# A change to a kernel

A Trainium2 kernel in Tile. Each change is traced through the code before it is run; then its result is given, and at the end why.

## The inputs

From the reference program:

~~~python
D_MODEL = 1024
BATCH = 1
SEQ = 512
DEPTH = 1
CHUNK = 64
QBLK = 128
N_MIXERS = 4
N_MEM = 256
ATT_HEADS = 16
ATT_HD = D_MODEL // ATT_HEADS
ML_HEADS = 4
ML_DK = D_MODEL // 2 // ML_HEADS
ML_DV = D_MODEL // ML_HEADS
GLA_HEADS = 4
GLA_DK = D_MODEL // 2 // GLA_HEADS
GLA_DV = D_MODEL // GLA_HEADS
GLA_RANK = 16
GLA_TAU = 16.0
XA_HEADS = 4
XA_HD = D_MODEL // XA_HEADS
D_FF = 2816
CONV_W = 3
DN_ALPHA = (2.0 * DEPTH) ** 0.25
DN_BETA = (8.0 * DEPTH) ** -0.25
LN_EPS = 1e-5
RMS_EPS = 1e-6
FOX_F_BIAS = 2.0
ML_F_BIAS = 3.0
SB_IN = 3 * D_MODEL
FOX_IN = 3 * D_MODEL + ATT_HEADS
ML_WIDTHS = [ML_HEADS * ML_DK, ML_HEADS * ML_DK, ML_HEADS * ML_DV, ML_HEADS * ML_DV, ML_HEADS, ML_HEADS]
GLA_WIDTHS = [GLA_HEADS * GLA_DK, GLA_HEADS * GLA_DK, GLA_HEADS * GLA_DV, GLA_HEADS * GLA_DV, GLA_RANK]
F32 = jnp.float32
HEAD_A = 64
N_HEADS_A = 8
C_A = N_HEADS_A * HEAD_A
R_DECAY = 64
R_ICLR = 64
R_VRES = 32
GN_EPS = HEAD_A * 1e-5
C_B = 512
C_C = 512
N_POOL_GROUPS = 4
def setup_inputs(seed=0):
    out = dict(first_inputs(seed))
    for name, value in second_inputs(seed + 1).items():
        if name != "x":
            out[name + "_2"] = value
    return out
def setup_inputs(seed=0):
    import zlib
    import numpy as np
    out = dict(_drawn_inputs(seed))
    spreads = {}
    factors = {'ffn_conv_b': 4.148,
     'rwkv_w_up_2': 28.766,
     'rwkv_a0_2': 4.333,
     'rwkv_k_k_2': 13.595,
     'rwkv_gn_b_2': 7.606,
     'rwkv_k_a_2': 2.693}
    for name, (base, spread) in spreads.items():
        noise = np.random.default_rng([zlib.crc32(name.encode()), seed]).standard_normal(out[name].shape)
        drawn = base * np.exp(spread * noise) if base else spread * noise
        out[name] = __import__('jax').numpy.asarray(drawn.astype(out[name].dtype))
    for name, factor in factors.items():
        out[name] = (out[name] * factor).astype(out[name].dtype)
    return out
~~~

## The kernel

This version passes the check below. Parts that the changes do not touch are left out, as marked.

~~~python
import math
import functools
from contextlib import ExitStack
import concourse.bass as bass
import concourse.tile as tile
from concourse import mybir
from concourse._compat import with_exitstack
from concourse.masks import make_identity
F32 = mybir.dt.float32
F32R = mybir.dt.float32r
I32 = mybir.dt.int32
AF = mybir.ActivationFunctionType
ALU = mybir.AluOpType
PSUM = bass.MemoryType.PSUM
P = 128
S = 512
D = 1024
KC = D // P
NT = S // P
M = 256
HD = 64
CH = 64
NCH = S // CH
NPAIR = 8
FF = 2816
NF = FF // P
ALPHA = 2.0 ** 0.25
LN_EPS = 1e-5
RMS_EPS = 1e-6
MAGIC = 0x5F3759DF
COLS = {}
_at = 0
for _n, _w in (("ffw0", 2 * NF), ("ffw1", 2 * NF), ("ffw2", 2 * NF), ("ffb", 2 * NF), ("mu", 17), ("w0", 4), ("a0", 4),
               ("k_k", 4), ("k_a", 4), ("r_k", 4), ("gn_w", 4), ("gn_b", 4), ("cw0", 4), ("cw1", 4), ("cw2", 4),
               ("pool_scale", 4), ("inv", 16)):
    COLS[_n] = _at
    _at += _w
C0 = float(math.exp(-0.5))
GN_EPS = 64e-5
def f32(ap):
    return ap.bitcast(F32)
class Split:
    def __init__(self, hi, lo):
        self.hi, self.lo = hi, lo
WAIT = {
    "quant": 1550, "turn1": 9, "turn2": 6, "sn0": 1, "sn1": 4, "sn2": 3, "sn3": 3, "st0": 5, "st1": 4, "st2": 5, "st3": 4,
    "gate": 4, "p1": 2, "p2": 5, "p3": 4, "p4": 3, "ac": 2, "tk": 2, "inv": 1, "invn": 2, "pw0": 4, "pw1": 4,
    "pw2": 6, "pw3": 7, "mx": 4, "ysp": 1, "gl": 1, "xc": 10, "x1": 1, "x2": 2, "x3": 2, "so": 2, "mp": 2, "pp": 1,
    "ss": 2, "us": 3, "ye": 4, "yo": 3, "yt": 1, "at0": 1, "at1": 1, "at2": 1, "at3": 1, "at4": 1,
    "at5": 2, "mh0": 2, "mh1": 3, "mh2": 1, "mh3": 2, "mh4": 1, "mix": 2, "as7": 2, "qa": 1650, "as": 1,
}
@with_exitstack
def model_kernel(ctx: ExitStack, tc: tile.TileContext, a: dict, out: bass.AP, dbg: dict):
    nc = tc.nc
    stop = dbg.get("stop")
    V, G, A, T = nc.vector, nc.gpsimd, nc.scalar, nc.tensor
    ctx.enter_context(tc.manual_schedule())
    const = ctx.enter_context(tc.tile_pool(name="const", bufs=1))
    wp = ctx.enter_context(tc.tile_pool(name="wp", bufs=1))
    big = ctx.enter_context(tc.tile_pool(name="big", bufs=1))
    sm = ctx.enter_context(tc.tile_pool(name="sm", bufs=1))
    psp = ctx.enter_context(tc.tile_pool(name="psp", bufs=1, space=PSUM))
    ALLS = slice(None)
    tok = lambda t: slice(t * P, (t + 1) * P)
    rows = lambda c: slice(32 * c, 32 * c + 32)
    hrow = lambda e: slice(HD * e, HD * e + HD)
    c3 = lambda x: x.rearrange("p (c t) -> p c t", t=CH)
    def bank(tag, name, shape=None):
        return psp.tile(shape or [P, S], F32, tag=tag, bufs={"g": 3, "a": 2, "b": 2, "c": 1}[tag], name=name)
    def bigt(name, shape, dt=F32R):
        return big.tile(shape, dt, tag="B", bufs=5, name=name)
    def big_split(name, shape):
        return Split(bigt(name + "h", shape), bigt(name + "l", shape))
    def sub(s, *idx):
        return Split(s.hi[idx], s.lo[idx])
    units = []
    spare_units = set()
    loaded, conved, taken, ringed, freed = [0], [0], [0], [0], [0]
    raws, ready, spare = {}, {}, []
    RAW, CONV = 2, 4
    raw_of = [lambda: wp.tile([P, 1024], F32, tag="wr", bufs=RAW, name="wr")]
    ahead, lo_ring = [3], [V]
    def w_load():
        i = loaded[0]
        if i >= len(units) or i >= conved[0] + RAW * len(raw_of):
            return False
        raws[i] = raw_of[i % len(raw_of)]()
        u = units[i]
        nc.sync.dma_start(raws[i] if len(u.shape) == 2 else raws[i].rearrange("p (k m) -> p k m", m=M), u)
        loaded[0] += 1
        return True
    def w_conv():
        i = conved[0]
        if i >= loaded[0]:
            return False
        if i in spare_units:
            if not spare:
                return False
            w = spare.pop(0)
            lo_of = V
        elif ringed[0] >= freed[0] + CONV:
            return False
        else:
            w = Split(wp.tile([P, 1024], F32R, tag="wh", bufs=CONV, name="wh"),
                      wp.tile([P, 1024], F32R, tag="wl", bufs=CONV, name="wl"))
            ringed[0] += 1
            lo_of = lo_ring[0]
        raw = raws.pop(i)
        A.copy(w.hi, raw)
# ... lines 110 to 113 left out
    def w_take():
        i = taken[0]
        taken[0] += 1
        while i not in ready:
            w_load()
            if not w_conv():
                assert i in ready, "no room for the weights"
        return ready.pop(i)
    def w_done(n=1):
        freed[0] += n
    def pump():
        w_load()
        if conved[0] < taken[0] + ahead[0]:
            w_conv()
        w_load()
    def view(w, k, n):
        return Split(w.hi.rearrange("p (k n) -> p k n", k=k, n=n), w.lo.rearrange("p (k n) -> p k n", k=k, n=n))
    back = []
    clock = [0]
    wait = dict(WAIT, **dbg.get("wait", {}))
    quant = [wait["qa"]]
    def tick():
        for b in list(back):
            if b[1] > 0:
                b[1] -= 1
                continue
            try:
                b[1] = (next(b[0]) or 1) - 1
            except StopIteration:
                back.remove(b)
        pump()
    def drain():
        while back:
            tick()
    def until(done):
        while not done():
            tick()
    def beside(gen, wait=0):
        back.append([gen, wait])
    def together(*gens):
        left = [[g, 0] for g in gens]
        while left:
            for b in list(left):
                if b[1] > 0:
                    b[1] -= 1
                    continue
                try:
                    b[1] = (next(b[0]) or 1) - 1
                except StopIteration:
                    left.remove(b)
            if left:
                yield
    def mm(ps, l, r, start, stop):
        T.matmul(ps, l, r, start=start, stop=stop)
        clock[0] += max(r.shape[-1], 256) / 2.4
        if clock[0] >= quant[0]:
            clock[0] = 0
            return True
        return False
    def mm3(ps, pairs, start=True, stop=True, ticks=True):
        n = len(pairs)
        for z in range(3):
            for j, (l, r) in enumerate(pairs):
                due = mm(ps, (l.hi, l.hi, l.lo)[z], (r.hi, r.lo, r.hi)[z], start=start and z == 0 and j == 0,
                         stop=stop and z == 2 and j == n - 1)
                if due and ticks:
                    tick()
    def split_from(ps, hi, lo):
        A.copy(hi, ps)
        V.tensor_tensor(lo, ps, f32(hi), ALU.subtract)
    def split_to(x, hi, lo, eng=G):
        A.copy(hi, x)
        eng.tensor_tensor(lo, x, f32(hi), ALU.subtract)
        return Split(hi, lo)
    def gemm_T(ps, w, x, t0=0, t1=S):
        wv = view(w, KC, P)
        mm3(ps, [(sub(wv, ALLS, k), sub(x, ALLS, k, slice(t0, t1))) for k in range(KC)])
    def chunk(x, n=S, tag="g"):
        ps = bank(tag, "ps_chunk")
        gemm_T(ps[:, 0:n], w_take(), x, 0, n)
        w_done()
        return ps
    def chunks_by_halves(tags, x):
        pss = [bank(t, "ps_lead") for t in tags]
        ws = [w_take() for _ in tags]
        for ps, w in zip(pss, ws):
            gemm_T(ps[:, 0:256], w, x, 0, 256)
        def rest(ps, w):
            until(lambda: len(turned) == NT)
            gemm_T(ps[:, 256:S], w, x, 256, S)
            w_done()
            return ps
        return [functools.partial(rest, ps, w) for ps, w in zip(pss, ws)]
    def rsqrt(v, eps, fill=()):
        fill = list(fill)
        n = v.shape[1]
        new = lambda name: sm.tile([P, n], F32, tag=f"rs{n}", bufs=12, name=name)
        ve, nv, y, t = new("rs_v"), new("rs_n"), new("rs_y"), new("rs_t")
        V.tensor_scalar(ve, v, eps, None, ALU.add)
        V.tensor_scalar(nv, v, eps, -0.5, ALU.add, ALU.mult)
        V.tensor_scalar(y.bitcast(I32), ve.bitcast(I32), -0.5, float(MAGIC), ALU.mult, ALU.add)
        for _ in range(3):
            if n == 1:
                V.scalar_tensor_tensor(t, y, nv, y, ALU.mult, ALU.mult)
            else:
                V.tensor_tensor(t, y, y, ALU.mult)
                V.tensor_tensor(t, t, nv, ALU.mult)
            if fill:
                fill.pop(0)()
            V.scalar_tensor_tensor(y, t, 1.5, y, ALU.add, ALU.mult)
            if fill:
                fill.pop(0)()
        while fill:
            fill.pop(0)()
        return y
    def col(name, j=0, n=1):
        o = COLS[name] + j
        return colp[:, o:o + n]
    def row_param(make, src, name):
        t = make(name, [P, D])
        nc.sync.dma_start(t, src.partition_broadcast(P))
        return t
    parts = [(0, 14), (14, 22)]
    KEEP_AT = NF - 2
    POOLS = (3, 2, 1, 0)
    def rows_units(name, *steps):
        for n, cs in steps:
            for c in cs:
                if n:
                    spare_units.add(len(units))
                units.append(a[name][n, c])
    MEM_AT = 6
    for hp in range(NPAIR):
        if hp == MEM_AT:
            for u in range(2):
                spare_units.add(len(units))
                units.append(a["memT"][4 * u:4 * u + 4].rearrange("k p m -> p k m"))
        qk = [a["w_qk"][hp], a["w_qk"][NPAIR + hp]]
        v = lambda g: [a["w_v"][g, 0], a["w_v"][g, 1]]
        units += qk + v(0) if hp == 0 else qk + v((hp + 1) // 2) if hp % 2 and hp < 7 else qk
    units += [a["w_xk"][c] for c in range(8)]
    rows_units("w_o", (0, range(4)), (1, range(4)))
    units += [a["w_xv"][n, c] for n in range(2) for c in range(4)]
    units += [a["w_xq"][c] for c in range(8)]
    rows_units("w_xo", (0, range(3)), (1, range(3)), (0, [3]), (1, [3]))
    for f0, f1 in parts:
        for c in range(f0, f1):
            if c == KEEP_AT:
                rows_units("w_dn", (1, range(f0 // 2, f1 // 2)))
            units += [a["w_ff"][j] for j in (c, NF + c)]
        if f1 == NF:
            rows_units("w_dn", (0, range(f0 // 2, f1 // 2)))
        else:
            units += [a["w_dn"][n, c] for n in range(2) for c in range(f0 // 2, f1 // 2)]
    units += [a["w_in"][16]]
    units += [a["w_in"][4 * n + p] for p in (0, 1) for n in range(3)]
    units += [a["w_in"][c + i] for i in range(4) for c in (21, 25, 17, 29)]
    merge_units = lambda n: [u for d in range(0, 8, 2)
                             for u in (a["w_in"][41 + 8 * n + d], a["w_br"][n, d // 2], a["w_in"][42 + 8 * n + d])]
    units += merge_units(1)
    units += [a["w_in"][4 * n + p] for p in (2, 3) for n in range(3)]
    units += [a["w_in"][c + i] for i in POOLS for c in (33, 37)]
    units += [a["w_in"][12 + p] for p in (0, 1)]
    units += merge_units(2)
    units += [a["w_in"][12 + p] for p in (2, 3)]
    units += [a["w_in"][41 + d] for d in range(KC)] + [a["w_br"][0, d] for d in range(4)]
    rows_units("w_out", (1, range(4)), (0, range(4)))
    xT = big_split("xT", [P, KC, S])
    yT = big_split("yT", [P, NPAIR, S])
    x_raw = {}
    at_ctx = ExitStack()
    at = at_ctx.enter_context(tc.tile_pool(name="at", bufs=1))
    def att(tag, bufs, name, shape=None, dt=F32):
        return at.tile(shape or [P, S], dt, tag=tag, bufs=bufs, name=name)
    def load_x(k):
        x_raw[k] = att("w", 5, "xr")
        nc.sync.dma_start(x_raw[k], a["xT"][k])
    def conv_x(k):
        xr = x_raw.pop(k)
        A.copy(xT.hi[:, k], xr)
        V.tensor_tensor(xT.lo[:, k], xr, f32(xT.hi[:, k]), ALU.subtract)
    om = const.tile([P, 17], F32, name="om")
    oka = const.tile([P, 4], F32, name="oka")
    bd1 = const.tile([P, 2, HD], F32, name="bd1")
    bd1r = const.tile([P, 2, HD], F32R, name="bd1r")
    wup = const.tile([P, 512], F32, name="wup")
    def small_constants():
        V.tensor_scalar(om, col("mu", 0, 17), -1.0, 1.0, ALU.mult, ALU.add)
        V.tensor_scalar(oka, col("k_a", 0, 4), -1.0, 1.0, ALU.mult, ALU.add)
        nc.sync.dma_start(wup[0:64], a["w_up"])
        nc.sync.dma_start(wup[64:128], a["a_up"])
        G.memset(bd1, 0.0)
        for e in range(2):
            G.memset(bd1[hrow(e), e], 1.0)
        G.tensor_copy(bd1r, bd1)
    raw2 = [wp.tile([P, 1024], F32, tag="wr", bufs=RAW, name="wr") for _ in range(2)]
    first = [Split(wp.tile([P, 1024], F32R, tag="wh", bufs=CONV, name="wh"),
                   wp.tile([P, 1024], F32R, tag="wl", bufs=CONV, name="wl")) for _ in range(2)]
    def first_load(c, o):
        nc.sync.dma_start(raw2[c][:, o], units[c][:, o])
    def first_conv(c, o):
        A.copy(first[c].hi[:, o], raw2[c][:, o])
        V.tensor_tensor(first[c].lo[:, o], raw2[c][:, o], f32(first[c].hi[:, o]), ALU.subtract)
    FIRST = [(0, slice(0, 256)), 0, (1, slice(0, 256)), 1, (0, slice(256, 1024)), 2, (1, slice(256, 1024)), 3, 4, 5, 6, 7]
    order = [f for f in FIRST if f not in (5, 6, 7)]
    for f in order:
        load_x(f) if isinstance(f, int) else first_load(*f)
    for f in FIRST:
        if isinstance(f, int):
            conv_x(f)
            if f + 5 < KC:
                load_x(f + 5)
        else:
            first_conv(*f)
    for n in (loaded, conved, ringed):
        n[0] = 2
    ready.update(enumerate(first))
    colp = const.tile([P, a["cols"].shape[1]], F32, name="colp")
    nc.sync.dma_start(colp, a["cols"])
    ident = const.tile([P, P], F32, name="ident")
    make_identity(nc, ident)
    masks = at.tile([P, 3, S], F32, name="masks")
# ... lines 336 to 339 left out
    def qk_tile(name):
        return att("qk", 7, name, dt=F32R)
    k_lo = [at.tile([P, S], F32R, name=f"kl{e}") for e in range(2)]
    for e in range(2):
        A.mul(k_lo[e][hrow(1 - e)], masks[hrow(1 - e), 0], 0.0)
    def gemm_q(ps=None):
        if ps is None:
            ps = chunk(xT)
        q = [qk_tile("q") for _ in range(2)]
        for e in range(2):
            A.copy(q[e][hrow(e)], ps[hrow(e)])
        for e in range(2):
            own = hrow(e)
            V.tensor_tensor(q[e][hrow(1 - e)], ps[own], f32(q[e][own]), ALU.subtract)
        return q
    def gemm_k(ps=None):
        if ps is None:
            ps = chunk(xT)
        k = [Split(qk_tile("kh"), lo) for lo in k_lo]
        for o in range(2):
            for e in range(2):
                A.copy(k[e].hi[hrow((e + o) % 2)], ps[hrow(e)])
        for e in range(2):
            own = hrow(e)
            V.tensor_tensor(k[e].lo[own], ps[own], f32(k[e].hi[own]), ALU.subtract)
        return k
    vws = []
    def gemm_v(vs, t):
        if not vws:
            vws.extend(view(w_take(), 4, 256) for _ in range(2))
        ps = bank("g", "ps_v", [P, 2, 2, HD])
        mm3(ps.rearrange("p a b d -> p (a b d)"),
            [(sub(xT, ALLS, k, tok(t)), sub(vws[k // 4], ALLS, k % 4)) for k in range(KC)])
        if t == NT - 1:
            vws.clear()
            w_done(2)
        v = att("v", 8, "v", [P, 2, 4, HD], F32R)
        A.copy(v[:, :, 0::3, :], ps)
        V.tensor_tensor(v[:, :, 1:3, :], ps, f32(v[:, :, 0::3, :]), ALU.subtract)
        vs.append(v)
    def attention(hp, q, k, vs):
        w, wT = {}, {}
        def scores(ps, e, i, o):
            n = (i + 1) * P
            for z, part in enumerate((k[e].hi, k[e].lo)):
                T.matmul(ps[:, o:o + n], q[e][:, tok(i)], part[:, 0:n], start=z == 0, stop=z == 1)
        def weights_of(pss, m):
            keep = att("keep", 2, "keep")
            n = S // len(pss)
            for j, ps in enumerate(pss):
                A.activation(keep[:, j * n:(j + 1) * n], ps[:, 0:n], AF.Sigmoid, scale=-0.125)
            r = att("r", 2, "r")
            V.tensor_tensor_scan(r[:, ::-1], keep[:, ::-1], masks[:, m, ::-1], 1.0, ALU.mult, ALU.max)
            t = att("w", 5, "w")
            G.tensor_tensor(t[:, 0:S - 1], r[:, 1:S], r[:, 0:S - 1], ALU.subtract)
            zero = {0: t[:, 127:512:384], 1: t[:, 511:512], 2: t[:, 255:512:256]}[m]
            G.memset(zero, 0.0)
            return t
        def group(parts):
            ps = bank("b", "ps_t", [P, 4, P])
            s = Split(att("wth", 5, "wth", dt=F32R), att("wtl", 5, "wtl", dt=F32R))
            for n, (e, i, j) in enumerate(parts):
                src, o = w[e, i]
                T.transpose(ps[:, n], src[:, o + j * P:o + (j + 1) * P], ident)
                wT.setdefault((e, j), (s, n))
            split_from(ps.rearrange("p a b -> p (a b)"), s.hi, s.lo)
        pss = [bank("a", "ps_s") for _ in range(2)]
# ... lines 407 to 422 left out
        def values(e):
            ps = bank("ca"[e], "ps_o")
            for j in range(4):
                s, n = wT[e, j]
                wid = (4 - j) * P
                lhs = vs[j][:, hp % 2, 2 * e:2 * e + 2, :].rearrange("p a d -> p (a d)")
                for z, part in enumerate((s.hi, s.lo)):
                    T.matmul(ps[:, j * P:S], lhs, part[:, n * P:n * P + wid],
                             start=(j == 0 and z == 0), stop=(j == 3 and z == 1))
            own, oth = hrow(e), hrow(1 - e)
            A.copy(tmp[own], ps[oth])
            V.tensor_tensor(y[own], ps[own], tmp[own], ALU.add)
# ... lines 435 to 446 left out
        split_to(y, yT.hi[:, hp], yT.lo[:, hp])
    memT = bigt("memT", [P, 2, KC, M])
    memT = Split(memT[:, 0], memT[:, 1])
    for u in range(2):
        spare.append(Split(*[x[:, 4 * u:4 * u + 4].rearrange("p k m -> p (k m)") for x in (memT.hi, memT.lo)]))
    vs = {0: [], 1: [], 2: [], 3: []}
    for hp in range(NPAIR):
# ... lines 454 to 462 left out
        else:
            pss = [bank("g", "ps_chunk") for _ in range(2)]
            ws = [view(w_take(), KC, P) for _ in range(2)]
            for c in range(KC):
                for ps, w in zip(pss, ws):
                    mm3(ps, [(sub(w, ALLS, c), sub(xT, ALLS, c))], start=c == 0, stop=c == KC - 1)
            w_done(2)
            q, k = gemm_q(pss[0]), gemm_k(pss[1])
        if hp == 0:
# ... lines 472 to 479 left out
    small_constants()
    quant[0] = wait["quant"]
    kT = bigt("kT", [P, 2, KC, M])
    kT = Split(kT[:, 0], kT[:, 1])
    hres = bigt("hres", [P, NT, D], F32)
    for t in range(NT):
        nc.sync.dma_start(hres[:, t], a["x"][t])
    for c in range(KC):
        ps = chunk(memT, M)
        split_from(ps[:, 0:M], kT.hi[:, c], kT.lo[:, c])
    drain()
    def dump(tiles):
        for k, t in enumerate(tiles):
            nc.sync.dma_start(out[k], t)
    if stop == "y1":
# ... lines 495 to 502 left out
    def half(t, n):
        return hres[:, t, n * 512:(n + 1) * 512]
    def row_stats(t, n):
        if n == 0:
            stats[t] = sm.tile([P, 2, 6], F32, tag="bn", bufs=4, name="bn")
        V.bn_stats(stats[t][:, n], half(t, n))
    def add_residual(ps, t, n, scale=ALPHA):
        if scale is None:
            V.tensor_tensor(half(t, n), half(t, n), ps, ALU.add)
        else:
            V.scalar_tensor_tensor(half(t, n), half(t, n), scale, ps, ALU.mult, ALU.add)
    def moments(t):
        mv = sm.tile([P, 2], F32, tag="mv", bufs=4, name="mv")
        V.bn_aggr(mv, stats[t])
        return mv
    def layer_norm(pool, t, g, b):
        mv = moments(t)
        tmp = pool.tile([P, D], F32, tag="lnt", bufs=1, name="lnt")
        def centred(o):
            o = slice(o, o + 256)
            V.scalar_tensor_tensor(tmp[:, o], hres[:, t, o], mv[:, 0:1], g[:, o], ALU.subtract, ALU.mult)
        rs = rsqrt(mv[:, 1:2], LN_EPS, [functools.partial(centred, o) for o in range(0, D, 256)])
        for n in range(2):
            cs = slice(512 * n, 512 * n + 512)
            V.scalar_tensor_tensor(half(t, n), tmp[:, cs], rs, b[:, cs], ALU.mult, ALU.add)
    def to_T(src, hT, t, c, diag=None):
        ps = bank("b", "ps_hT", [P, 4, P])
        for k in range(4):
            s = src[:, (4 * c + k) * P:(4 * c + k + 1) * P]
            if diag is None:
                T.transpose(ps[:, k], s, ident)
            else:
                T.matmul(ps[:, k], s, diag, start=True, stop=True)
        d = (ALLS, slice(4 * c, 4 * c + 4), tok(t))
        split_from(ps, hT.hi[d], hT.lo[d])
    PLAN = [((0, 1), 0, 0, 8), ((0,), 1, 0, 8), ((1,), 1, 0, 8)] + [((t,), n, 0, 8) for t in (2, 3) for n in range(2)]
    PLAN2 = [((0, 1), 0, 0, 8), ((2,), 0, 0, 8)] + [((t,), 1, 0, 8) for t in range(3)] + [((3,), n, 0, 8) for n in range(2)]
    def gemm_rows(x, finish, room, plan=PLAN, kept=()):
        ws = {}
        if room:
            spare.extend(room)
            ahead[0] = 4
        else:
            ws.update(kept)
        pss = {}
        for step in plan:
            if callable(step):
                step()
                continue
            ts, n, k0, k1 = step
            for k in range(k0, k1):
                if (n, k // 2) not in ws:
                    ws[n, k // 2] = view(w_take(), 2, 512)
                for t in ts:
                    if k == 0:
                        pss[t, n] = bank("g", "ps_rows")
                    mm3(pss[t, n], [(sub(x(k), ALLS, tok(t)), sub(ws[n, k // 2], ALLS, k % 2))], start=k == 0, stop=k == 7)
                if k % 2 and n == 0 and ts[-1] == 3:
                    w_done()
            if k1 == 8:
                for t in ts:
                    finish(t, n, pss.pop((t, n)))
        ahead[0] = 3
    def run_ahead(room):
        spare.extend(room)
        ahead[0] = 8
    def kept_units():
        return {(1, k): view(w_take(), 2, 512) for k in range(4)}
    def spare_in(h, l):
        h, l = (x.rearrange("p a b -> p (a b)").rearrange("p (u n) -> p u n", n=1024) for x in (h, l))
        return [Split(h[:, i], l[:, i]) for i in range(4)]
    turned = set()
    def turn(src, hT, t, diag=None):
        for c in range(2):
            to_T(src, hT(), t, c, diag)
            if c == 0:
                yield
        turned.add(t)
    xa_ctx = ExitStack()
    xa = xa_ctx.enter_context(tc.tile_pool(name="xa", bufs=1))
    def four(name, shape, dt=F32):
        return xa.tile(shape, dt, tag="four", bufs=2, name=name)
    gb1, gb = [], []
    xa_big = lambda name: xa.tile([P, KC, S], F32R, tag="hT", bufs=2, name=name)
    hT = Split(xa_big("h1Th"), xa_big("h1Tl"))
    def finish_norm(pool, gb, hT, turn_wait):
        def finish(t, n, ps):
            add_residual(ps, t, n)
            row_stats(t, n)
            if n == 1:
                layer_norm(pool, t, *gb)
                beside(turn(hres[:, t], hT, t), wait[turn_wait])
        return finish
    def eight(name, shape):
        return xa.tile(shape, F32R, tag="eight", bufs=2, name=name)
    gemm_rows(lambda k: sub(yT, ALLS, k), finish_norm(xa, gb1, lambda: hT, "turn1"),
              spare_in(eight("wxh", [P, 8, 512]), eight("wxl", [P, 8, 512])),
              PLAN2[:2] + [lambda: gb1.extend(row_param(four, a[n][0], n) for n in ("ln_g", "ln_b"))] + PLAN2[2:])
    vm = eight("vm", [P, 2, 2, D])
    vm = Split(vm[:, 0], vm[:, 1])
    for n in range(2):
        pss = [bank(t, "ps_v2") for t in ("gg", "gc")[n]]
        for k in range(KC):
# ... lines 606 to 609 left out
            if k % 2:
                w_done()
        for m in range(2):
            d = (ALLS, m, slice(n * 512, (n + 1) * 512))
# ... lines 614 to 620 left out
    def memory_head(h):
        pT = Split(four("pTh", [P, 2, S], F32R), four("pTl", [P, 2, S], F32R))
        prs = []
        for t0 in (0, 2):
# ... lines 625 to 628 left out
            mx, nm, sums, ri = (sm.tile([P, 2], F32, tag=n, bufs=4, name=n) for n in ("mx", "nm", "sums", "ri"))
            V.reduce_max(mx, ps, mybir.AxisListType.X)
            V.tensor_scalar(nm, mx, -1.0 / 16, None, ALU.mult)
            e = xa.tile([P, 2, M], F32, tag="e", bufs=2, name="e")
# ... lines 633 to 635 left out
            for u in range(2):
                V.tensor_scalar(e[:, u], e[:, u], ri[:, u:u + 1], None, ALU.mult)
            prs.append(e)
            yield wait[f"mh{t0 // 2}"]
        for t0, pr in zip((0, 2), prs):
            ps = bank("b", "ps_pT", [P, 2, 2, P])
            for u in range(2):
                for m in range(2):
                    T.transpose(ps[:, m, u], pr[:, u, m * P:(m + 1) * P], ident)
            d = (ALLS, ALLS, slice(t0 * P, (t0 + 2) * P))
            split_from(ps.rearrange("p m u t -> p m (u t)"), pT.hi[d], pT.lo[d])
            yield wait[f"mh{2 + t0 // 2}"]
        for c in range(2):
            ps = bank("ca"[c], "ps_o2")
            o = h * 256 + c * P
            mm3(ps, [(sub(vm, ALLS, m, slice(o, o + P)), sub(pT, ALLS, m)) for m in range(2)], ticks=False)
            split_from(ps, oT[2 * h + c].hi, oT[2 * h + c].lo)
            attended.add(2 * h + c)
    for i, t in enumerate((bigt("oT0", [P, 4, 2, S]), eight("oT1", [P, 4, 2, S]))):
        for c in range(4):
            oT[4 * i + c] = Split(t[:, c, 0], t[:, c, 1])
    def in_turn(gens, n):
        for i in range(n):
            while len(gens) == i:
                yield
            yield from gens[i]
            yield wait["mh4"]
    heads = []
    until(lambda: len(turned) == NT)
    turned.clear()
    for c in range(KC):
        ps = chunk(hT)
        split_from(ps, qT.hi[:, c], qT.lo[:, c])
        if c % 2:
            heads.append(memory_head(c // 2))
            if c == 1:
                beside(in_turn(heads, 4))
    def after_heads():
        drain()
        gb.extend(row_param(four, a[n][1], n) for n in ("ln_g", "ln_b"))
    room = spare_in(xa_big("wxh"), xa_big("wxl"))
    h2 = {}
    def h2T():
        if not h2:
            h2["t"] = big_split("h2T", [P, KC, S])
        return h2["t"]
    def oT_of(k):
        until(lambda: k in attended)
        return oT[k]
    gemm_rows(oT_of, finish_norm(xa, gb, h2T, "turn2"), room,
              [((0, 1), 0, 0, 6), ((0,), 1, 0, 6), after_heads, ((0, 1), 0, 6, 8), ((0,), 1, 6, 8)] + PLAN[2:])
    hT = h2T()
    if stop == "h2":
        dump([hres[:, t] for t in range(NT)])
        xa_ctx.close()
        return
    xa_ctx.close()
    ff_ctx = ExitStack()
    ff = ff_ctx.enter_context(tc.tile_pool(name="ff", bufs=1))
    ff_row = lambda n, s: ff.tile(s, F32, name=n)
    ln_g, ln_b = (row_param(ff_row, a[n][2], n) for n in ("ln_g", "ln_b"))
    pre = row_param(ff_row, a["pre_w"][0], "pre")
    dram = ctx.enter_context(tc.tile_pool(name="dram", bufs=1, space=bass.MemoryType.DRAM))
    x2 = dram.tile([NT, P, D], F32, name="x2")
    h3 = {}
    def h3T():
        if not h3:
            h3["t"] = big_split("h3T", [P, KC, S])
        return h3["t"]
    gv = {}
    gv_big = {}
    def conv(j, ps):
        cw = lambda r: col(f"ffw{r}", j)
        c = ff.tile([P, S], F32, tag="c", bufs=6, name="c")
        A.activation(c, ps, AF.Identity, scale=cw(2), bias=col("ffb", j))
        for r in (1, 0):
            V.scalar_tensor_tensor(c[:, 2 - r:S], ps[:, 0:S - 2 + r], cw(r), c[:, 2 - r:S], ALU.mult, ALU.add)
        return c
    def gated(f, cg, cv):
        end = f == NF - 1
        A.activation(cg, cg, AF.Gelu_apprx_tanh)
        (V if end else G).tensor_tensor(cv, cg, cv, ALU.mult)
        yield wait["gl" if end else "gate"]
        if f < 8:
            if f % 4 == 0:
                gv_big[f // 4] = bigt("gvb", [P, 4, 2, S])
            g = gv_big[f // 4][:, f % 4]
        else:
            g = ff.tile([P, 2, S], F32R, tag="gv", bufs=8, name="gv")
        gv[f] = split_to(cv, g[:, 0], g[:, 1], V if end else G)
    until(lambda: {0, 1} <= turned)
    lead = chunks_by_halves("ggga", hT)
    for pi, (f0, f1) in enumerate(parts):
        if pi:
            run_ahead(spare_in(bigt("wxh", [P, 8, 512]), bigt("wxl", [P, 8, 512])))
        for f in range(f0, f1):
            if f == KEEP_AT:
                kept = kept_units()
            cs = []
            for isv in range(2):
                ps = lead.pop(0)() if lead else chunk(hT)
                cs.append(conv(f + NF * isv, ps))
            beside(gated(f, *cs))
        last = pi == 1
        def gated_of(f):
            until(lambda: f in gv)
            return gv[f]
        def finish_down(t, n, ps):
            add_residual(ps, t, n, None if last else ALPHA)
            if last:
                row_stats(t, n)
                if n == 1:
                    layer_norm(ff, t, ln_g, ln_b)
                    if stop != "x2":
                        beside(second_in(t, *second_norm(t)), wait[f"sn{t}"])
        def second_norm(t):
            nc.sync.dma_start(x2[t], hres[:, t])
            ms = sm.tile([P, 2], F32, tag="ms2", bufs=4, name="ms")
            hp = ff.tile([P, D], F32, tag="hp", bufs=2, name="hp")
            for n in range(2):
                cs = slice(512 * n, 512 * n + 512)
                sq = ff.tile([P, 512], F32, tag="sq", bufs=2, name="sq")
                A.activation(sq, half(t, n), AF.Square, accum_out=ms[:, n:n + 1])
                G.tensor_tensor(hp[:, cs], half(t, n), pre[:, cs], ALU.mult)
            return ms, hp
        def second_in(t, ms, hp):
            ms2 = sm.tile([P, 1], F32, tag="ms", bufs=4, name="ms2")
            V.tensor_scalar(ms2, ms[:, 0:1], ms[:, 1:2], 1.0 / D, ALU.add, ALU.mult)
            nx = rsqrt(ms2, RMS_EPS)
            diag = None
            if t < NT - 1:
                A.mul(hp, hp, nx)
            else:
                diag = ff.tile([P, P], F32, tag="diag", bufs=1, name="diag")
                V.tensor_scalar(diag, ident, nx, None, ALU.mult)
            yield wait[f"st{t}"]
            yield from turn(hp, h3T, t, diag)
        if last:
            turned.clear()
            gemm_rows(lambda k: gated_of(f0 + k), finish_down, (), kept=kept)
        else:
            for n in range(2):
                pss = [bank(t, "ps_d") for t in ("aabb" if n == 0 else "gggc")]
                for f in range(f0, f1):
                    if (f - f0) % 2 == 0:
                        w = view(w_take(), 2, 512)
                    for t in range(NT):
                        mm3(pss[t], [(sub(gated_of(f), ALLS, tok(t)), sub(w, ALLS, (f - f0) % 2))], start=f == f0, stop=f == f1 - 1)
                    if (f - f0) % 2:
                        w_done()
                for t in range(NT):
                    finish_down(t, n, pss[t])
    if stop == "x2":
        dump([hres[:, t] for t in range(NT)])
        ff_ctx.close()
        return
    until(lambda: {0, 1} <= turned)
    hT = h3T()
    lead = chunks_by_halves("ggga", hT)
    until(lambda: len(turned) == NT)
    drain()
    ff_ctx.close()
    b2 = ctx.enter_context(tc.tile_pool(name="b2", bufs=1))
    def slot(name, shape=None, dt=F32):
        return b2.tile(shape or [P, S], dt, tag="p", bufs=20, name=name)
    def temp(name, shape=None, dt=F32):
        return b2.tile(shape or [P, S], dt, tag="e", bufs=6, name=name)
    def double(name):
        return b2.tile([P, NT, 4, CH], F32, tag="d", bufs=2, name=name)
    def quad(name, shape, dt=F32):
        return b2.tile(shape, dt, tag="q4", bufs=3, name=name)
    reset = b2.tile([P, NCH, CH], F32, name="reset")
    G.memset(reset, 1.0)
    G.memset(reset[:, :, 0:1], 0.0)
    tri = b2.tile([P, 2, CH], F32, name="tri")
    id64 = b2.tile([P, CH], F32, name="id64")
    G.memset(tri, 1.0)
    for e in range(2):
        for z in range(2):
            v = tri[hrow(e), z]
            G.affine_select(out=v, in_=v, pattern=[[1, CH]], compare_op=ALU.is_gt if z == 0 else ALU.is_ge,
                            fill=0.0, base=0, channel_multiplier=-1)
        G.tensor_copy(id64[hrow(e)], ident[hrow(e), hrow(e)])
    def proj_in():
        return lead.pop(0)() if lead else chunk(hT)
    def shifted(j, name, make):
        ps = proj_in()
        s = make(name)
        A.activation(s, ps, AF.Identity, scale=om[:, j:j + 1])
        V.scalar_tensor_tensor(s[:, 1:S], ps[:, 0:S - 1], col("mu", j), s[:, 1:S], ALU.mult, ALU.add)
        return s
    def silu(x, name, ps=False, make=temp):
        sg = make(name + "_s")
        A.activation(sg, x, AF.Sigmoid)
        (V if ps else G).tensor_tensor(sg, x, sg, ALU.mult)
        return sg
    NB2 = 2
    misc = bigt("misc", [P, 16, 2, P], F32)
    ar = misc[:, 0:8].rearrange("p (q z h) e d -> p q z (h e d)", q=2, z=2)
    vu = misc[:, 8:16]
    wa = b2.tile([P, S], F32, name="wa")
    pc = b2.tile([P, NB2, NCH, 1], F32, name="pc")
    rkv, bvs, keep = {}, {}, {}
    ycur, zss, ysplit, normed = {}, {}, set(), set()
    kr = lambda h: slice(CH * h, CH * h + CH)
    ur = lambda h: slice(CH * (1 - h), CH * (1 - h) + CH)
    sts = ar[:, :, 0].rearrange("p q (g d) -> p q g d", d=CH)
    def rwkv_pair(p, ab, abd, a21):
        r, k, v = rkv.pop(p)
        q = p % NB2
        sg, ai = slot("sg"), slot("ai")
        for z, (o, b) in enumerate(((sg, "w0"), (ai, "a0"))):
            ps = bank("b", "ps_wa")
            T.matmul(ps, wup[hrow(z), tok(p)], wa[hrow(z)], start=True, stop=True)
            A.activation(o, ps, AF.Sigmoid, bias=col(b, p))
        sq = slot("sq")
        A.activation(sq, k, AF.Square, scale=col("k_k", p))
        cs = slot("cs")
        V.tensor_tensor_scan(cs, reset.rearrange("p c t -> p (c t)"), sg, 0.0, ALU.mult, ALU.add)
        yield wait["p1"]
        ps = bank("b", "ps_ss")
        for t in range(NT):
            T.matmul(ps[:, 2 * t:2 * t + 2], sq[:, tok(t)], bd1[:, :, 0], start=True, stop=True)
        ss = sm.tile([P, 8], F32, tag="ss", bufs=2, name="ss")
        V.tensor_scalar(ss, ps[:, 0:8], 1e-24, None, ALU.max)
# ... lines 861 to 866 left out
        dec = b2.tile([P, NCH, CH + 1], F32, tag="dec", bufs=1, name="dec")
# ... lines 868 to 872 left out
        ps = bank("b", "ps_ri")
# ... lines 874 to 884 left out
        ps = bank("b", "ps_rk")
# ... lines 886 to 901 left out
        def tokens(src):
            ps = bank("b", "ps_tok", [P, 4, P])
            for t in range(NT):
                T.transpose(ps[:, t], src[:, tok(t)], ident)
            return ps
        ps = tokens(v)
# ... lines 908 to 933 left out
        for h in range(2):
            ps = tokens(kbh.rearrange("p t z i -> p (t z i)")[:, 512 * h:512 * h + 512])
            kbt.append(slot("kbt", [P, 4, P]))
            A.copy(kbt[h], ps)
            yield wait["tk"]
        ps = bank("c", "ps_av", [P, NT, 2, CH])
# ... lines 940 to 947 left out
    def rwkv_steps(b):
        pairs = (2 * b, 2 * b + 1)
        ab = quad("ab", [64, 32, 32])
        abd = dram.tile([NB2, 2, NT, 2, 2, 32, 32], F32, name=f"abd{b}")
        xtd = dram.tile([NB2, 2, NT, 4, 32, 32], F32, name=f"xtd{b}")
        a21 = slot("a21", [P, NB2, 8, 32])
        def prepared(p):
            while p not in rkv:
                yield
            if p % 2:
                yield wait["pp"]
            yield from rwkv_pair(p, ab, abd, a21)
# ... lines 960 to 965 left out
        for j in range(31):
            n = 31 - j
            tm = b2.tile([64, 256], F32, tag="tm", bufs=1, name="tm")[:, 0:(j + 1) * n].rearrange("p (c i) -> p c i", i=n)
# ... lines 969 to 984 left out
        def blocks(l, r, of, to):
            ps = bank("b", "ps_x", [P, 16, 32])
            for n in range(16):
                for h in range(2):
                    T.matmul(ps[rows(2 * h + to), n], l[rows(2 * h + of), n], r[rows(2 * h + of), n], start=True, stop=True)
            return ps
        ps = blocks(a21.rearrange("p q n i -> p (q n) i"), xn, 0, 1)
# ... lines 992 to 994 left out
        ps = blocks(t1, xc[:, :, 32:64], 1, 0)
# ... lines 996 to 999 left out
        def chunk_solve(p):
            at_, av = keep[p][:2]
            q = p % NB2
            pss = [bank("a", "ps_w", [P, NT, 2, CH]) for _ in range(2)]
            for z, x in enumerate((at_, av)):
                for t in range(NT):
                    for e in range(2):
# ... lines 1007 to 1032 left out
        def chunk_adds(p):
            kbt = keep[p][2]
            q = p % NB2
            ps = bank("c", "ps_n", [P, NCH, CH])
            for g in range(NCH - 1):
                for e in range(2):
                    T.matmul(ps[hrow(e), g], kbt[g // 4][:, g % 4, hrow(e)], vu[:, g, q, hrow(e)],
                             start=g == 0, stop=g == NCH - 2)
            A.copy(sts[:, q, 0:NCH - 1], ps[:, 0:NCH - 1])
# ... lines 1042 to 1048 left out
        for g in range(1, NCH - 1):
            ps = bank("c", "ps_st", [P, NB2, CH])
            for q, p in enumerate(pairs):
                for e in range(2):
                    T.matmul(ps[hrow(e), q], mt[p][hrow(e), g], sts[hrow(e), q, g - 1], start=q == 0, stop=q == 1)
# ... lines 1054 to 1062 left out
        for g in range(NCH):
            t, h = divmod(g, 2)
            for q, p in enumerate(pairs):
                for e in range(2):
                    T.matmul(ys[e][kr(h), q, t], keep[p][3][e][:, g], vu[:, g, q, hrow(e)],
                             start=False, stop=g >= NCH - 2 and q == 1)
        yt = vu.rearrange("p g q d -> p (g q d)")[:, 0:1024].rearrange("p (q t e d) -> p q t e d", q=2, t=NT, e=2)
        mv = sm.tile([P, 2, 2, NT, 2], F32, tag="gmv", bufs=2, name="gmv")
        for e in range(2):
            for q in range(2):
                for t in range(NT):
                    bs = sm.tile([P, 6], F32, tag="gbs", bufs=4, name="gbs")
# ... lines 1075 to 1079 left out
        va = sm.tile([P, 2, 2, NT], F32, tag="gva", bufs=2, name="gva")
# ... lines 1081 to 1085 left out
        yield wait["ye"]
        for q, p in enumerate(pairs):
            ps = bank("b", "ps_yT")
            for t in range(NT):
# ... lines 1090 to 1095 left out
    def new_y(name):
        ysplit.clear()
        ycur["t"] = bigt(name, [P, 2, 4, S])
    def y_split(i, x):
        yield wait["ysp"]
        split_to(x, ycur["t"][:, 0, i], ycur["t"][:, 1, i])
        ysplit.add(i)
    def rwkv_out(p):
        while p not in zss:
            yield
        o = temp("yo")
        V.scalar_tensor_tensor(o, bvs[p], col("gn_b", p), zss.pop(p), ALU.add, ALU.mult)
        yield wait["yo"]
        ya[p] = split_to(o, slot("yah", dt=F32R), slot("yal", dt=F32R))
    def short_conv(i):
        ps = proj_in()
        cu = temp("cu")
        A.copy(cu, ps)
        ps = proj_in()
# ... lines 1115 to 1119 left out
        ps = proj_in()
# ... lines 1121 to 1124 left out
    def pool(i, pw):
        x = temp("pu")
        A.copy(x, proj_in())
        pooled = {}
        beside(pool_window(i, x, pooled))
        zs = silu(proj_in(), "pz", ps=True)
        beside(pool_mix(i, pw, pooled, zs), wait["mix"])
# ... lines 1132 to 1145 left out
    def pool_mix(i, pw, pooled, zs):
        while not pooled:
            yield
        yield wait["mx"]
        ps = bank("b", "ps_mix")
        mm3(ps, [(sub(pw, ALLS, i), pooled["h"])], ticks=False)
        V.scalar_tensor_tensor(zs, ps, col("pool_scale", i), zs, ALU.mult, ALU.mult)
        yield from y_split(i, zs)
    def gate(g):
        A.activation(g, proj_in(), AF.Sigmoid)
        return g
    def merge(n):
        if "t" not in mT:
            mT["t"] = bigt("merged", [P, KC, S], F32)
        merged = mT["t"]
        y = [sub(Split(ycur["t"][:, 0], ycur["t"][:, 1]), ALLS, i) for i in range(4)] if n else ya
        for d in range(KC):
            g = gate(temp("gate")) if n else gates[:, d]
            if d % 2 == 0:
                w = w_take()
            wv = Split(*[x.rearrange("p (c k n) -> p c k n", c=2, k=4) for x in (w.hi, w.lo)])
            if n:
                until(lambda: len(ysplit) == 4)
            ps = bank("g", "ps_br")
            mm3(ps, [(sub(wv, ALLS, d % 2, k), y[k]) for k in range(4)])
            if d % 2:
                w_done()
            if n == 1:
                V.tensor_tensor(merged[:, d], ps, g, ALU.mult)
# ... lines 1175 to 1184 left out
    ps = proj_in()
    A.activation(wa, ps, AF.Identity, scale=om[:, 16:17])
    V.scalar_tensor_tensor(wa[:, 1:S], ps[:, 0:S - 1], col("mu", 16), wa[:, 1:S], ALU.mult, ALU.add)
    A.activation(wa[0:64], wa[0:64], AF.Tanh)
    def rwkv_all():
        for b in range(2):
            yield from rwkv_steps(b)
    def rwkv_in(b):
        for p in (2 * b, 2 * b + 1):
            rkv[p] = tuple(shifted(4 * n + p, "rkv"[n], slot) for n in range(3))
# ... lines 1195 to 1208 left out
    for p in range(4):
# ... lines 1210 to 1213 left out
        if p < 2:
            until(lambda: p in normed)
            beside(rwkv_out(p), 2)
    gates = bigt("gates", [P, KC, S], F32)
    for d in range(KC):
        gate(gates[:, d])
# ... lines 1220 to 1227 left out
    def fin(d):
        m = mT["t"][:, d]
        mg[d] = Split(mgh[:, d], slot("mgl", dt=F32R))
        A.copy(mg[d].hi, m)
        V.tensor_tensor(mg[d].lo, m, f32(mg[d].hi), ALU.subtract)
    post = quad("post", [P, D])
    nc.sync.dma_start(post, a["post_w"][0].partition_broadcast(P))
    run_ahead(spare_in(bigt("wxh", [P, 8, 512]), bigt("wxl", [P, 8, 512])))
    raw_of.append(lambda: quad("wr", [P, 1024]))
    mgh = bigt("mgh", [P, KC, S])
    merge(0)
    xr, oh = {}, {}
    def load_xr():
        for t in range(NT):
            xr[t] = [slot("xr") for _ in range(2)]
            for z in range(2):
                nc.sync.dma_start(xr[t][z], x2[t][:, 512 * z:512 * z + 512])
    def finish_out(t, n, ps):
        cs = slice(512 * n, 512 * n + 512)
        if n == 0:
            stats[t] = sm.tile([P, 2, 6], F32, tag="bn", bufs=4, name="bn")
        V.bn_stats(stats[t][:, n], ps)
        if n == 1:
            mv = moments(t)
            ms = sm.tile([P, 1], F32, tag="ms", bufs=4, name="ms")
            V.scalar_tensor_tensor(ms, mv[:, 0:1], mv[:, 0:1], mv[:, 1:2], ALU.mult, ALU.add)
        o = oh[t, n] = temp("oh")
        def scaled(z):
            z = slice(z, z + 512 // (1 + n))
            V.tensor_tensor(o[:, z], ps[:, z], post[:, cs][:, z], ALU.mult)
        if n == 0:
            scaled(0)
            return
        rs = rsqrt(ms, RMS_EPS, [functools.partial(scaled, z) for z in (0, 256)])
        for z in (1, 0):
            cs = slice(512 * z, 512 * z + 512)
# ... lines 1264 to 1267 left out
def pack(inputs):
# ... lines 1269 to 1271 left out
    def cols(w):
        k, n = w.shape
        return w.reshape(k // P, P, n // P, P).transpose(2, 1, 0, 3).reshape(n // P, P, k)
    def rows(w, n, kc):
        k, m = w.shape
        return w.reshape(k // (P * kc), kc, P, m // n, n).transpose(3, 0, 2, 1, 4).reshape(m // n, k // (P * kc), P, kc * n)
    def tok(x):
        return x.T.reshape(x.shape[1] // P, P, x.shape[0])
# ... lines 1280 to 1299 left out
    r["cols"] = np.concatenate([v.reshape(-1, P).T for v in vecs] + [inv], axis=1)
    r["w_in"] = cols(s("w_in"))
    wb = s("w_branch")
    r["w_br"] = np.stack([cols(wb[n]).reshape(4, 2, P, 512).transpose(0, 2, 1, 3).reshape(4, P, 1024) for n in range(3)])
# ... lines 1304 to 1311 left out
def build(nc, arrays, out_shape, dbg):
    args = {n: nc.dram_tensor(f"in_{n}_dram", v.shape, mybir.dt.from_np(v.dtype), kind="ExternalInput").ap()
            for n, v in arrays.items()}
    out = nc.dram_tensor("out_0_dram", out_shape, F32, kind="ExternalOutput").ap()
    with tile.TileContext(nc) as tc:
        model_kernel(tc, args, out, dbg)
def kernel(**inputs):
    import concourse.bacc as _bacc
    from concourse.bass_utils import run_bass_kernel_spmd as _run
    nc = _bacc.Bacc("TRN2", target_bir_lowering=False, num_devices=1)
    arrays = pack(inputs)
    build(nc, arrays, (1, S, D), {})
    r = _run(nc, [{f"in_{n}_dram": v for n, v in arrays.items()}], core_ids=[0])
    return r.results[0]["out_0_dram"]
~~~

## The check

Each version is built for the chip and then run in the instruction-level simulator with its race detector on. The run must end, and the outputs must be finite and agree with the reference within bounds. A version can fail by a data race, a semaphore race, a deadlock, NaN or inf, wrong values, a read of memory that it has not written, or a refusal by the build. The simulator fills memory that was never written with NaN and refuses most reads of bytes that still belong to an earlier tile. Tile gives a tile its slot at its first write; tiles of one tag take their slots in the order in which the code first writes them, while other ready work may be reordered; a deadlock over slots is found when the kernel is built.

## Change 1, to the kernel above

~~~diff
--- before.py
+++ after.py
@@ -43,7 +43,7 @@
     def __init__(self, hi, lo):
         self.hi, self.lo = hi, lo
 WAIT = {
-    "quant": 1550, "turn1": 9, "turn2": 6, "sn0": 1, "sn1": 4, "sn2": 3, "sn3": 3, "st0": 5, "st1": 4, "st2": 5, "st3": 4,
+    "quant": 1550, "turn1": 6, "turn2": 6, "sn0": 1, "sn1": 4, "sn2": 5, "sn3": 3, "st0": 5, "st1": 4, "st2": 5, "st3": 4,
     "gate": 4, "p1": 2, "p2": 5, "p3": 4, "p4": 3, "ac": 2, "tk": 2, "inv": 1, "invn": 2, "pw0": 4, "pw1": 4,
     "pw2": 6, "pw3": 7, "mx": 4, "ysp": 1, "gl": 1, "xc": 10, "x1": 1, "x2": 2, "x3": 2, "so": 2, "mp": 2, "pp": 1,
     "ss": 2, "us": 3, "ye": 4, "yo": 3, "yt": 1, "at0": 1, "at1": 1, "at2": 1, "at3": 1, "at4": 1,
@@ -193,17 +193,18 @@
         gemm_T(ps[:, 0:n], w_take(), x, 0, n)
         w_done()
         return ps
-    def chunks_by_halves(tags, x):
+    def chunks_by_halves(tags, x, spares=0):
         pss = [bank(t, "ps_lead") for t in tags]
         ws = [w_take() for _ in tags]
         for ps, w in zip(pss, ws):
             gemm_T(ps[:, 0:256], w, x, 0, 256)
-        def rest(ps, w):
+        def rest(ps, w, ring):
             until(lambda: len(turned) == NT)
             gemm_T(ps[:, 256:S], w, x, 256, S)
-            w_done()
+            if ring:
+                w_done()
             return ps
-        return [functools.partial(rest, ps, w) for ps, w in zip(pss, ws)]
+        return [functools.partial(rest, ps, w, i >= spares) for i, (ps, w) in enumerate(zip(pss, ws))]
     def rsqrt(v, eps, fill=()):
         fill = list(fill)
         n = v.shape[1]
@@ -265,8 +266,9 @@
             rows_units("w_dn", (0, range(f0 // 2, f1 // 2)))
         else:
             units += [a["w_dn"][n, c] for n in range(2) for c in range(f0 // 2, f1 // 2)]
-    units += [a["w_in"][16]]
-    units += [a["w_in"][4 * n + p] for p in (0, 1) for n in range(3)]
+    rows_of_in = [a["w_in"][16]] + [a["w_in"][4 * n + p] for p in (0, 1) for n in range(3)]
+    spare_units.update(range(len(units), len(units) + 2))
+    units += rows_of_in
     units += [a["w_in"][c + i] for i in range(4) for c in (21, 25, 17, 29)]
     merge_units = lambda n: [u for d in range(0, 8, 2)
                              for u in (a["w_in"][41 + 8 * n + d], a["w_br"][n, d // 2], a["w_in"][42 + 8 * n + d])]
@@ -701,6 +703,8 @@
     def h3T():
         if not h3:
             h3["t"] = big_split("h3T", [P, KC, S])
+            lead_w = bigt("wl2", [P, 2, 2, 1024])
+            spare.extend(Split(lead_w[:, u, 0], lead_w[:, u, 1]) for u in range(2))
         return h3["t"]
     gv = {}
     gv_big = {}
@@ -791,7 +795,7 @@
         return
     until(lambda: {0, 1} <= turned)
     hT = h3T()
-    lead = chunks_by_halves("ggga", hT)
+    lead = chunks_by_halves("gggaac", hT, 2)
     until(lambda: len(turned) == NT)
     drain()
     ff_ctx.close()
~~~

### Trace

1. The diff, in order.
 - `WAIT`: `turn1` goes from 9 to 6 and `sn2` from 3 to 5. These are tick counts only.
 - `chunks_by_halves`: a `spares` argument is added, and the first `spares` leads skip `w_done()`.
 - `units`: the order is the same, but the first two (`w_in[16]`, `w_in[0]`) join `spare_units`.
 - `h3T`: a new tile `lead_w` [P,2,2,1024] F32R in tag "B" (bufs=5), split into two entries of `spare`.
 - Lead tags: `"ggga"` becomes `"gggaac"` with `spares=2`, so six PSUM banks instead of four.

2. `WAIT`. `turn1` delays `beside(turn(...))` after the first layer norm; `sn2` delays `second_in(2)`. Each consumer polls: `until(lambda: len(turned) == NT)`, `until(lambda: {0, 1} <= turned)`. Those lines hold the consumers back for any count, so the numbers alone lose no data.

3. Does the weight ring still balance? Six leads call `w_take()` before any `w_done()`. Two come from `spare` and four from the ring, where `ringed[0] >= freed[0] + CONV` allows four. Earlier ring units are freed by the `w_done()` calls of `gemm_rows` for n == 0 with `ts[-1] == 3`, and by chunk.
 - In the last `gemm_rows` PLAN's n=0 steps are (0,1), (2,), (3,), each over k 0..8. At t=3 the odd k give four `w_done()`, so all four ring units are freed.
 - Leads 0 and 1 skip `w_done`, and `i >= spares` frees the other four. The count closes.

4. Lead banks. "g" has 3, "a" 2, "c" 1, so `"gggaac"` fits exactly. "a" and "c" were last used by `ps_d` in part 0, and their readers are the `finish_down` adds already emitted. `turn` uses "b" only. After the leads, `proj_in()` pops index 0 first, which matches the unit order w_in[16], 0, 4, 8, 1, 5. This closes on `lead.pop(0)()`.

5. Do the earlier `spare` users mix with the two new entries? memT supplies 2 for 2 units; `w_o` n=1 4 for 4; `w_xo` n=1 4 for 4; `w_dn` n=1 of part 1 4 for 4, taken by `kept_units()` at `KEEP_AT` = 20. These units all precede `w_in[16]`, so `spare` is empty when conversion reaches it, until `h3T` extends it. The shape of each entry, [P,1024], matches `view(w, KC, P)`. Bytes: 2*2*1024*4 = 16 KiB, the same as the other "B" tiles, so no growth.

6. Which five "B" slots are occupied when `lead_w` is first written? Tiles in the feed-forward part: `hres` (NT*D*4 = 16 KiB), `h2Th`, `h2Tl`, and two `gvb` for f = 0..3 and 4..7. That is 5. At `pi == 1` `wxh` and `wxl` take the `gvb` slots after the first down projection. In the last `gemm_rows`: `hres`, `wxh`, `wxl`, and the two h2T slots, which are dead after chunk f = 21.
 - On the first `h3T()` call, `turn` runs `to_T(src, hT(), t, c, diag)` straight away, and its `split_from(ps, hT.hi[d], hT.lo[d])` writes `h3Th` and `h3Tl` into the two h2T slots.
 - `lead_w` is therefore a sixth tile. It can only follow the release of `hres`, `wxh` or `wxl`.

7. When do those release? `kept` holds all four n=1 units in `wxh`/`wxl` (`spare_in` gives four units, each with a hi in one and a lo in the other). They are read by `mm3` in every n=1 step; the last is `((3,), 1, 0, 8)`, the end of PLAN. `hres` is read and written by `finish_down(3, 1)` later still, and read by `second_norm(3)`.

8. When is `lead_w` first written? Each mm adds 512/2.4 = 213; with `quant` 1550 a tick falls every 8 matmuls, and a step of one t has 24, so 3 ticks.
 - After `((0,), 1)`, `second_in(0)` is added with sn0 = 1. Tick 1 decrements, tick 2 runs it to `yield wait["st0"]` = 5, ticks 3 to 6 decrement, tick 7 calls `turn` and so `h3T()`.
 - Steps after: (1,n=1) ticks 1-3, (2,n=0) ticks 4-6, (2,n=1) ticks 7-9, (3,0) 10-12, (3,1) 13-15. Tick 7 lies in (2, n=1).
 - The same tick ends in `pump()`. `ahead[0]` is still 8 from `run_ahead`, since `room` is `()`. All w_dn n=0 units were taken in step 0, so the next unit is `w_in[16]`, loaded long before. `spare` is now non-empty, so `w_conv` pops it and emits `A.copy(w.hi, raw)`.

9. Can that copy wait without harm? The kernel enters `tc.manual_schedule()`, and its tick counts place work by emission order, so ACT is taken to execute in code order (the Trainium skill gives ScalarE's and VectorE's queues as strict FIFO once issued). The copy then stands on ACT until (3, n=1) matmuls end. Could PE reach them alone? Banks "g": (2,1), (3,0), (3,1) fit in three, so PSUM alone does not block. That part of the suspicion closes.

10. What else stands on PE before (3, n=1) ends? `second_in(1)` is added at the end of (1, n=1), after tick 3, with sn1 = 4: ticks 4-7 decrement, tick 8 runs it, after the copy of tick 7. It emits `A.mul(hp, hp, nx)` on ACT, behind the blocked copy. st1 = 4: ticks 9-11 decrement, and tick 12 runs `turn(hp, h3T, 1)`, whose `T.transpose(ps[:, k], s, ident)` reads that `hp`. Tick 12 precedes (3, n=1).
 - The circle: ACT copy to `lead_w` waits for a "B" slot; the slot waits for the (3,1) matmuls; PE before them waits for the transposes of t=1; these wait for `A.mul`, behind the copy. Choosing `hres` is no way out: it needs those same matmuls through `add_residual`.

11. Part of `w_conv` is left out (the lo write), but the `A.copy(w.hi, raw)` line is printed and suffices. The one escape is a scheduler that moves the unready copy behind later ACT work; `manual_schedule` speaks against that, though its exact behaviour is not printed.

12. Weighing: ring counts, banks, shapes and lead order close. The sixth "B" tile does not: its first write is emitted some eight ticks before any of the five slots can be released, and ACT work needed for that release is emitted after it. The forecast is a slot deadlock found at the build.

Verdict before the run: it deadlocks (chance of passing: 22 in 100).

### Result

The version deadlocked.

~~~text
DeadlockException: Deadlock detected!
Tile wl2_6619 (needed by I-6627, InstTensorCopy from kernel.py::109) is waiting for a slot of tag 'B' of pool 'big' (bufs=5); all of that tag's slots are held by h3Th_6617, h3Tl_6618, hres_2126, wxh_5773, wxl_5774.
Tile wr_6629 (needed by I-6630, InstDMACopy from kernel.py::89) is waiting for a slot of tag 'wr' (without tag= or offset=, a tile's tag is its name) of pool 'wp' (bufs=2); all of that tag's slots are held by wr_6356, wr_6396.
If the tiles on a line above must be live at the same time, raise bufs= for their tag or give some of them another tag.
  line 1327, in kernel: build(nc, arrays, (1, S, D), {})
  line 1320, in build: with tile.TileContext(nc) as tc:
~~~

## Trying a fix

Steps 6 to 8 and 10 found it: `wl2_6619` needs a sixth "B" slot, and the message's holders are `h3Th_6617`, `h3Tl_6618`, `hres_2126`, `wxh_5773`, `wxl_5774`. The spare entries must appear only after the last `gemm_rows`; `wr_6629` only queues behind the stuck copies.

~~~diff
--- before.py
+++ after.py
@@ -704,6 +704,4 @@
         if not h3:
             h3["t"] = big_split("h3T", [P, KC, S])
-            lead_w = bigt("wl2", [P, 2, 2, 1024])
-            spare.extend(Split(lead_w[:, u, 0], lead_w[:, u, 1]) for u in range(2))
         return h3["t"]
     gv = {}
@@ -794,4 +792,6 @@
         ff_ctx.close()
         return
+    lead_w = bigt("wl2", [P, 2, 2, 1024])
+    spare.extend(Split(lead_w[:, u, 0], lead_w[:, u, 1]) for u in range(2))
     until(lambda: {0, 1} <= turned)
     hT = h3T()
~~~

Every read of `wxh` and `wxl` now precedes the first write of `lead_w`, so its slot waits only for work already emitted. Until then `w_conv` returns False on the empty `spare`, and no `w_take()` asks for these units. Six leads still match two spare and four ring units. The remaining risk is bank "c": lead 5 must be finished before `ps_av` of pair 0, which the waits of `rwkv_pair` should leave time for, though some lines there are left out. Chance of passing: 83 in 100.

The patched version passed the check.

The pass confirms that the first write of `wl2` finds a slot after the last `gemm_rows`, and bears out the guess on left-out lines about bank "c"; the patched version was not run on a chip. "The spare entries must appear only after" is too strict: storage under another tag would not wait for these slots, and in tag "B" that place is sufficient, while the need is only that the release of at least one holder waits for nothing that stands behind the first write. The patch cures the fault for the check. It keeps six leads, but gives up converting their weights beside the last down projection.

## Why change 1 failed

The deciding rule is that a tile's first write needs a free slot of its tag, and that the slot it is to get must not itself wait for work that stands behind that write; the first half comes from the check's text and the message. Before the change `w_in[16]` and `w_in[0]` went into ring slots, and `h3T()` made only two "B" tiles, whose first writes took the slots that `h2T` had left.

On a chip. The build stops while the instructions are being ordered, so no program exists and nothing reaches a chip.

The trace in hindsight. Steps 6 to 8 decided it and hold: the five holders are those that the message lists, and the first write of the sixth tile falls in the (2, n=1) step, before `wxh`, `wxl` or `hres` can be released.

Steps 9 and 11 rested on a guess about `manual_schedule`, and step 11 on a partly left-out `w_conv`. The result settles that nothing moved the copy out of the way. It does not print the ACT-to-PE link of step 10, which stays likely. The pass of the patched version, with the same six leads and banks, agrees with steps 3 and 4.

To carry over. When a change adds a tile to a tag whose slots are all in use, list the holders at the tile's first write and the last read or write of each. Then check, under a manual schedule, whether work emitted after that write on the same engine is needed before any holder can be released.
